# A change to a kernel

A Trainium2 kernel in raw Bass for eight cores. Each change is traced through the code before it is run; then its result is given, and at the end why.

## The inputs

From the reference program:

~~~python
D_MODEL = 1024
BATCH = 32
SEQ = 2048
DEPTH = 2
GRID_W = 64
CTX_LEN = 256
D_MIX = D_MODEL
EPS = 1e-6
HEAD_DIM = 64
ATT_HEADS = 8
ATT_KV_HEADS = 2
ATT_GROUP = ATT_HEADS // ATT_KV_HEADS
ATT_WIDTH = ATT_HEADS * HEAD_DIM
WINDOW = 128
ATT_BLOCK = 128
ROPE_BASE = 10000.0
GLA_HEADS = 4
GLA_DV = 64
GLA_DK = 32
GLA_WIDTH = GLA_HEADS * GLA_DV
GLA_GATE_RANK = 16
GLA_GATE_NORM = 16.0
GLA_CHUNK = 64
CONV_WIDTH = D_MIX - ATT_WIDTH - GLA_WIDTH
CONV_K = 3
N_EXPERTS = 16
N_GROUPS = 4
EXPERTS_PER_GROUP = N_EXPERTS // N_GROUPS
TOP_K = 2
D_EXPERT = D_MODEL // 2
IN_SIZES = (ATT_WIDTH, ATT_KV_HEADS * HEAD_DIM, ATT_KV_HEADS * HEAD_DIM,
            GLA_HEADS * GLA_DK, GLA_HEADS * GLA_DK, GLA_WIDTH, GLA_WIDTH, GLA_GATE_RANK, GLA_GATE_RANK,
            CONV_WIDTH, CONV_WIDTH, CONV_WIDTH)
N_IN = sum(IN_SIZES)
kernel_name = 'hybrid_dit_swa_gla_shortconv_grouped_moe'
def setup_inputs(seed: int = 0) -> dict:
    key = jax.random.key(seed)
    ks = jax.random.split(key, 22)
    def nrm(k, shape, scale):
        return jax.random.normal(k, shape, jnp.float32) * scale
    return {
        'x': nrm(ks[0], (BATCH, SEQ, D_MODEL), 1.0),
        'c': nrm(ks[1], (BATCH, D_MODEL), 1.0),
        'ctx': nrm(ks[2], (BATCH, CTX_LEN, D_MODEL), 1.0),
        'c_ctx': nrm(ks[3], (D_MODEL,), 1.0),
        'w_ada': nrm(ks[4], (DEPTH, D_MODEL, 6 * D_MODEL), 0.3 * D_MODEL ** -0.5),
        'b_ada': nrm(ks[5], (DEPTH, 6 * D_MODEL), 0.05),
        'norm_mix_g': 1.0 + nrm(ks[6], (DEPTH, D_MODEL), 0.05),
        'norm_ffn_g': 1.0 + nrm(ks[7], (DEPTH, D_MODEL), 0.05),
        'w_in': nrm(ks[8], (DEPTH, D_MODEL, N_IN), D_MODEL ** -0.5),
        'q_norm_g': 1.0 + nrm(ks[9], (DEPTH, HEAD_DIM), 0.05),
        'k_norm_g': 1.0 + nrm(ks[10], (DEPTH, HEAD_DIM), 0.05),
        'attn_sink': nrm(ks[11], (DEPTH, ATT_HEADS), 0.5),
        'gla_gate_w': nrm(ks[12], (DEPTH, 2, GLA_GATE_RANK, GLA_HEADS * GLA_DK), GLA_GATE_RANK ** -0.5),
        'gla_gate_b': nrm(ks[13], (DEPTH, 2, GLA_HEADS * GLA_DK), 0.1),
        'gla_norm_g': 1.0 + nrm(ks[14], (DEPTH, GLA_DV), 0.05),
        'conv_w': nrm(ks[15], (DEPTH, CONV_K, CONV_WIDTH), CONV_K ** -0.5),
        'w_out': nrm(ks[16], (DEPTH, D_MIX, D_MODEL), D_MIX ** -0.5),
        'w_router': nrm(ks[17], (D_MODEL, N_EXPERTS), D_MODEL ** -0.5),
        'b_router': nrm(ks[18], (N_EXPERTS,), 0.01),
        'w_gate_e': nrm(ks[19], (DEPTH, N_EXPERTS, D_MODEL, D_EXPERT), D_MODEL ** -0.5),
        'w_up_e': nrm(ks[20], (DEPTH, N_EXPERTS, D_MODEL, D_EXPERT), D_MODEL ** -0.5),
        'w_down_e': nrm(ks[21], (DEPTH, N_EXPERTS, D_EXPERT, D_MODEL), D_EXPERT ** -0.5),
    }
~~~

## The kernel

This version passes the check below. Parts that the changes do not touch are left out, as marked.

~~~python
import contextlib
import numpy as np
import concourse.bass as bass
import concourse.mybir as mybir
from concourse.bass_utils import run_bass_kernel_spmd
F32 = mybir.dt.float32
BF16 = mybir.dt.bfloat16
I32 = mybir.dt.int32
AF = mybir.ActivationFunctionType
ALU = mybir.AluOpType
AX = mybir.AxisListType
NCORES = 8
NB = 4
D = 1024
S = 2048
L = 256
T = L + S
NT = T // 128
BLKS = [(0, 256), (256, 768), (768, 1280), (1280, 1792), (1792, 2304)]
# ... lines 20 to 25 left out
HROWS = 16 * RM + TS
# ... lines 27 to 40 left out
    for (st, n) in free[:-1]:
# ... lines 42 to 53 left out
class V:
# ... lines 55 to 60 left out
    def re(self, pat, **kw):
        return V(self.ap.rearrange(pat, **kw), self.keys, self.excl)
    def bc(self, axis, shape):
        return V(self.ap.unsqueeze(axis).to_broadcast(list(shape)), self.keys, self.excl)
# ... lines 65 to 67 left out
    def __init__(self, ap, name, G, excl=False):
        self.ap = ap
        self.name = name
        self.G = G
# ... lines 72 to 75 left out
    def all(self):
        return V(self.ap, _auto_keys(self.name, self.ap, self.G), self.excl)
def DR(ap, keys=()):
    return V(ap, keys)
# ... lines 80 to 107 left out
class Prog:
    ENGS = ("pe", "act", "dve", "pool", "sp")
    def __init__(self, nc):
# ... lines 111 to 113 left out
        self.last_w = {}
# ... lines 115 to 119 left out
        self.nseq = 0
# ... lines 121 to 123 left out
    def sbuf(self, name, shape, dtype, G=1024):
        t = self.es.enter_context(self.nc.sbuf_tensor(name, list(shape), dtype))
        return T_(t[:], name, G)
    def psum(self, name, shape, dtype=F32, G=2048):
        t = self.es.enter_context(self.nc.psum_tensor(name, list(shape), dtype))
        return T_(t[:], name, G, excl=True)
# ... lines 130 to 134 left out
    def op(self, eng, fn, reads=(), writes=(), dma_tag=None, after=None, nbytes=0):
        self.seq.append(dict(eng=eng, fn=fn, reads=tuple(reads), writes=tuple(writes), dma_tag=dma_tag,
                             after=after, nbytes=nbytes))
        self.nseq += 1
        return self.nseq - 1
    def commit(self, o):
        eng, fn, reads, writes, dma_tag = o["eng"], o["fn"], o["reads"], o["writes"], o["dma_tag"]
        idx = len(self.ops)
        rk = [k for v in reads if not v.excl for k in v.keys]
        wk = [k for v in writes for k in v.keys] + [k for v in reads if v.excl for k in v.keys]
        deps = set()
        for k in rk + wk:
            w = self.last_w.get(k)
            if w is not None:
                deps.add(w)
        for k in wk:
            r = self.readers.get(k)
            if r:
                deps.update(r.values())
        waits = []
        for d in deps:
            Dd = self.ops[d]
            if Dd["dma_tag"] is not None:
                waits.append(("dma", Dd["dma_tag"], self.tag_cum[Dd["dma_tag"]]))
            else:
                if Dd["eng"] == eng and eng == "pe":
                    continue
                Dd["flag"] = True
                waits.append(("eng", Dd["eng"], d))
        if o["after"] is not None:
            d = self.place[o["after"]]
# ... lines 166 to 170 left out
        self.ops.append(dict(eng=eng, fn=fn, waits=waits, dma_tag=dma_tag, flag=False, count=None))
        wks = set(wk)
        for k in wks:
            self.last_w[k] = idx
            self.readers[k] = {}
        for k in rk:
# ... lines 177 to 181 left out
        eng = o["eng"]
# ... lines 183 to 197 left out
    def flush(self, inorder=False):
# ... lines 199 to 208 left out
        last_w = {}
        readers = {}
        for i, o in enumerate(ops):
            rk = [k for v in o["reads"] if not v.excl for k in v.keys]
            wk = [k for v in o["writes"] for k in v.keys] + [k for v in o["reads"] if v.excl for k in v.keys]
            deps = set()
# ... lines 215 to 257 left out
        while left:
# ... lines 259 to 269 left out
            while pend[e] and pend[e][0][0] <= t:
                _, i = hpop(pend[e])
                hpush(ready[e], (-prio[i], i))
            _, i = hpop(ready[e])
            left -= 1
            free[e] = t + cost[i]
            end = free[e]
            if ops[i]["dma_tag"] is not None:
                dma_free = max(dma_free, end + 1500.0) + ops[i]["nbytes"] / 180.0
                end = dma_free + 500.0
# ... lines 280 to 287 left out
        self.ops.append(dict(eng=eng, fn=None, waits=[("dma", tag, self.tag_cum[tag])], dma_tag=None,
                             flag=False, count=None))
    def dma(self, eng, out, in_, tag, after=None):
        return self.op(eng, lambda e: e.dma_start(out=out.ap, in_=in_.ap), reads=[in_], writes=[out], dma_tag=tag,
                       after=after, nbytes=_nbytes(in_.ap))
    def scatter(self, dst, idx, src, tag):
        return self.op("pool", lambda e: e.indirect_dma_start(
            out=dst.ap, out_offset=bass.IndirectOffsetOnAxis(ap=idx.ap, axis=0), in_=src.ap, in_offset=None),
            reads=[src, idx], writes=[dst], dma_tag=tag, nbytes=_nbytes(src.ap))
# ... lines 297 to 300 left out
    def mm(self, out, lhsT, rhs, start=True, stop=True):
        return self.op("pe", lambda e: e.matmul(out.ap, lhsT.ap, rhs.ap, start=start, stop=stop),
                       reads=[lhsT, rhs], writes=[out])
    def transpose(self, out, in_, ident):
        return self.op("pe", lambda e: e.transpose(out.ap, in_.ap, ident.ap), reads=[in_, ident], writes=[out])
    def act(self, out, in_, func, bias=None, scale=None):
        reads = [in_]
        kw = {}
        if bias is not None:
            if isinstance(bias, V):
                reads.append(bias)
                kw["bias"] = bias.ap
            else:
                kw["bias"] = bias
        if scale is not None:
            if isinstance(scale, V):
                reads.append(scale)
                kw["scale"] = scale.ap
            else:
                kw["scale"] = scale
        return self.op("act", lambda e: e.activation(out.ap, in_.ap, func, **kw), reads=reads, writes=[out])
    def tt(self, out, a, b, op, eng="dve"):
        return self.op(eng, lambda e: e.tensor_tensor(out.ap, a.ap, b.ap, op), reads=[a, b], writes=[out])
    def ts(self, out, a, s1, op0, s2=None, op1=None, eng="dve"):
        reads = [a]
        x1 = s1
        if isinstance(s1, V):
            reads.append(s1)
            x1 = s1.ap
        x2 = s2
        if isinstance(s2, V):
            reads.append(s2)
            x2 = s2.ap
        if op1 is None:
            return self.op(eng, lambda e: e.tensor_scalar(out.ap, a.ap, x1, None, op0), reads=reads, writes=[out])
        return self.op(eng, lambda e: e.tensor_scalar(out.ap, a.ap, x1, x2, op0, op1), reads=reads, writes=[out])
    def stt(self, out, a, s, b, op0, op1, eng="dve"):
        reads = [a, b]
        x = s
        if isinstance(s, V):
            reads.append(s)
            x = s.ap
        return self.op(eng, lambda e: e.scalar_tensor_tensor(out.ap, a.ap, x, b.ap, op0, op1),
                       reads=reads, writes=[out])
    def copy(self, out, in_, eng="dve"):
# ... lines 346 to 348 left out
    def memset(self, out, val, eng="dve"):
        return self.op(eng, lambda e: e.memset(out.ap, val), reads=[], writes=[out])
    def reduce(self, out, in_, op, eng="dve"):
# ... lines 352 to 398 left out
class Ring:
    def __init__(self, items):
        self.items = items
        self.i = 0
    def next(self):
        x = self.items[self.i % len(self.items)]
        self.i += 1
        return x
class Arena:
    def __init__(self, P, name, nbytes, G=1024):
        self.t = P.es.enter_context(P.nc.sbuf_tensor(name, [128, nbytes // 2], BF16))
        self.name = name
        self.G = G
        self.nbytes = nbytes
    def view(self, off, shape, dtype, parts=128):
        n = 1
        for s in shape:
            n *= s
        nb = n * _dsize(dtype)
        assert off % 4 == 0 and off + nb <= self.nbytes, (off, nb, self.nbytes)
        ap = self.t[0:parts, off // 2:(off + nb) // 2]
        if dtype != BF16:
            ap = ap.bitcast(dtype)
        if len(shape) == 2:
            ap = ap.rearrange("p (a b) -> p a b", a=shape[0])
        elif len(shape) == 3:
            ap = ap.rearrange("p (a b c) -> p a b c", a=shape[0], b=shape[1])
        elif len(shape) == 4:
            ap = ap.rearrange("p (a b c d) -> p a b c d", a=shape[0], b=shape[1], c=shape[2])
        return T_(ap, self.name, self.G)
class Sub:
# ... lines 430 to 433 left out
    def view(self, off, shape, dtype, parts=128):
        n = 1
        for s in shape:
            n *= s
        assert off + n * _dsize(dtype) <= self.nbytes, (off, shape)
        return self.arena.view(self.base + off, shape, dtype, parts)
class Alloc:
    def __init__(self, arena, base, limit):
        self.arena = arena
        self.at = base
        self.limit = limit
    def __call__(self, shape, dtype, align=32):
        n = _dsize(dtype)
        for s in shape:
            n *= s
        n = (n + align - 1) // align * align
        v = self.arena.view(self.at, shape, dtype)
# ... lines 451 to 457 stand in the diff
    def din(name, shape, dt=F32):
        return nc.dram_tensor(name, list(shape), dt, kind="ExternalInput").ap()
    def dint(name, shape, dt):
        return nc.dram_tensor(name, list(shape), dt, kind="Internal").ap()
    xT_d = din("xT", [nb, 128, 8, T])
# ... lines 463 to 469 left out
    cos_d = din("cosT", [128, T])
    sin_d = din("sinT", [128, T])
# ... lines 472 to 488 left out
    tab_d = dint("tab", [HROWS, 1], I32)
# ... lines 490 to 495 left out
    cosb_d = dint("cosb", [128, T], BF16)
    sinb_d = dint("sinb", [128, T], BF16)
    BIG = Arena(P, "BIG", BIGB, G=256)
    HT = BIG.view(0, [8, T], BF16)
    YT0 = 36864
    YTA = BIG.view(YT0, [4, T], BF16)
    YTG = BIG.view(YT0 + 18432, [NT, 2, 128], BF16)
    OF = BIG.view(YT0 + 18432, [NT, 256], BF16)
    YTC = BIG.view(YT0 + 27648, [2, T], BF16)
    R0 = 73728
    IDENT = P.sbuf("IDENT", [128, 128], F32)
    CB16 = P.sbuf("CB16", [128, 8, 128], BF16, G=256)
    (C_ONES, C_LINC, C_USTR, C_UINC, C_LSTR, C_PERM, C_BD64, C_IDB) = range(8)
    SEL = P.sbuf("SEL", [128, 128], BF16)
    SELM = P.sbuf("SELM", [128, 4], F32)
    HMASK = P.sbuf("HMASK", [128, 8], F32)
    HM4 = P.sbuf("HM4", [128, 4], BF16)
    BDM = P.sbuf("BDM", [128, 256], BF16)
    MOD = P.sbuf("MOD", [128, 2, 48, 5], F32, G=64)
    GS = P.sbuf("GS", [128, 2, 2, 8, 5], F32, G=64)
    GN = P.sbuf("GN", [128, 2, 2, 8], F32, G=64)
    BADA = P.sbuf("BADA", [128, 2, 48], F32, G=64)
    CT = P.sbuf("CT", [128, 8, 5], F32)
    SC = P.sbuf("SC", [128, 8, 5], F32)
    QKG = P.sbuf("QKG", [128, 2, 2], F32)
    CW = P.sbuf("CW", [128, 2, 2, 3], F32)
    GNG = P.sbuf("GNG", [128, 2, 64], F32)
    WR32 = P.sbuf("WR32", [128, 8, 16], F32)
    BRT = P.sbuf("BRT", [128, 16], F32, G=64)
    SKE = P.sbuf("SKE", [128, 16], F32, G=64)
    ESK = P.sbuf("ESK", [128, 2, 512], BF16)
    GWB = P.sbuf("GWB", [128, 2, 256], BF16)
    NT0 = nb * NT
    POS = P.sbuf("POS", [128, 2, NT0], I32, G=64)
    POSF = P.sbuf("POSF", [128, 2, NT0], F32, G=64)
    POSY = P.sbuf("POSY", [128, 2, NT0], I32, G=64)
    GATE = P.sbuf("GATE", [128, 2, NT0], F32, G=64)
    BASE = P.sbuf("BASE", [128, 17], F32)
    IDX = P.sbuf("IDX", [128, 2, 51], I32, G=512)
    RC = P.sbuf("RC", [128, 452], F32)
    TOK = P.sbuf("TOK", [128, NT0], I32)
    K512, I17, I51, R51 = RC[:, 0:18], RC[:, 18:35], RC[:, 35:86], RC[:, 86:137]
    PCOL, W4, BINIT, TRI = RC[:, 137:138], RC[:, 138:142], RC[:, 142:159], RC[:, 160:449]
    PS = [P.psum("PS%d" % i, [128, 512], F32) for i in range(8)]
    PSH = [T_(PS[i].ap.bitcast(BF16), "PS%d" % i, 2048, excl=True) for i in range(8)]
# ... lines 541 to 546 left out
    P.dma("sp", HMASK.all(), DR(cst_d[:, 8, 0:8]), "c0")
    P.dma("pool", HM4.all(), DR(cst_d[:, 8, 2:6]), "c1")
# ... lines 549 to 559 left out
    P.dma("pool", TOK.all(), DR(tok_d[:, 0:NT0]), "c1")
    P.dma("pool", GWB.all(), DR(gw_d), "c1")
    P.flush()
    def precast(l, after=None):
        P.dma("pool", DR(wtmb_d[l], [("wtmb", l)]), DR(wtm_d[l]), "pt%d" % l, after=after)
        for n in (6, 7, 8, 11, 13, 9, 12, 14, 10, 0, 1, 4, 2, 3, 5):
            P.dma("pool", DR(wfmb_d[l, n], [("wfmb", l, n)]), DR(wfm_d[l, n].rearrange("p a b -> p (a b)")),
# ... lines 567 to 575 stand in the diff
                   [("tab0",)] + [("tab", c, k) for c in range(NT0) for k in range(2)]), ZT.all(), "c2")
    P.act(SKE.all(), SKE.all(), AF.Exp)
    P.act(SC.all(), CT.all(), AF.Exp, scale=-1.0)
    P.ts(SC.all(), SC.all(), 1.0, ALU.add)
# ... lines 580 to 592 stand in the diff
            if n in (15, 39):
                s = 0 if n == 15 else 1
                for c in range(8):
                    P.ts(GS[:, l, s, c, :], MOD[:, l, (3 * s + 1) * 8 + c, :], 1.0, ALU.add,
                         GN[:, l, s, c:c + 1], ALU.mult)
    def modv(l, kind, c, row):
        return MOD[:, l, kind * 8 + c, row:row + 1]
    casts = []
    cast_tags = Ring(["pc0", "pc1"])
    def queue_casts(l):
        for e in range(NEXP):
            r = slice(e * 128, (e + 1) * 128)
# ... lines 605 to 607 left out
    def emit_cast(after=None):
        if casts:
            o, i, key = casts.pop(0)
            P.dma("pool", DR(o, [key]), DR(i.rearrange("p a b -> p (a b)")), cast_tags.next(), after=after)
    A = Alloc(BIG, R0, BIGB)
    XB = [A([8, 512], F32) for _ in range(2)]
    WOUT = A([8, 1024], BF16)
    HF = Ring([A([512], F32) for _ in range(2)])
    TMW = Ring([A([512], F32) for _ in range(2)])
    H2 = A([8, 512], BF16)
    HK = Ring([(A([1024], BF16), "hk%d" % k) for k in range(2)])
    SQW = Ring([A([2, 512], BF16) for _ in range(2)])
    RSW = A([512], F32)
# ... lines 621 to 634 stand in the diff
        P.gather(ya.all(), DR(ys_d, ykeys), POSY[:, 0, c:c + 1], ta)
        P.gather(yb.all(), DR(ys_d, ykeys), POSY[:, 1, c:c + 1], tb)
        P.act(ya.all(), ya.all(), AF.Identity, scale=GATE[:, 0, c:c + 1], bias=0.0)
        P.stt(ya.all(), yb.all(), GATE[:, 1, c:c + 1], ya.all(), ALU.mult, ALU.add)
        return ya
# ... lines 640 to 643 left out
    def norm1(l, j, ykeys):
# ... lines 645 to 647 left out
        for hb in range(9):
            t0 = hb * 256
            row = 4 if hb == 0 else j
            x = XN[hb % 2]
            if l > 0:
                yas = [gather_y(j * NT + 2 * hb + q, YA, YB, ykeys) for q in range(2)]
                for c in range(8):
                    ps = tp.next()
                    for q in range(2):
                        P.transpose(ps[:, q * 128:(q + 1) * 128], yas[q][:, c * 128:(c + 1) * 128], IDENT.all())
                    P.stt(x[:, c, :], ps[:, 0:256], modv(l - 1, 5, c, row), x[:, c, :], ALU.mult, ALU.add)
                P.dma("sp", DR(xs_d[j, :, :, t0:t0 + 256], [("xs", j, hb)]), x.all(), "xns%d" % (hb % 2))
            for h in range(2):
                P.act(SQN[:, 4 * h:4 * h + 4, :], x[:, 4 * h:4 * h + 4, :], AF.Square)
            for c in range(8):
# ... lines 663 to 672 stand in the diff
        t0, t1 = BLKS[bi]
        src = xT_d if l == 0 else xs_d
        for c in range(0, 8, 2):
            P.dma("sp", XB[bi % 2][:, c:c + 2, 0:t1 - t0],
                  DR(src[j, :, c:c + 2, t0:t1], [("xs", j, h) for h in range(t0 // 256, t1 // 256)] if l else []),
                  "xb%d%d" % (bi % 2, c))
    def w_stage(l, j, blks, tiles):
        projps = Ring([PS[0], PS[1]])
        P.dma("sp", WOUT.all().re("p a b -> p (a b)"), DR(woutb_d[l], [("woutb", l)]), "wo")
        def part_a(bi):
            t0, t1 = BLKS[bi]
            n = t1 - t0
            row = 4 if bi == 0 else j
            x = XB[bi % 2]
            for d in range(8):
                ps = projps.next()
                for k in range(8):
                    if k < 4:
                        y = YTA[:, k, t0:t1]
                    elif k < 6:
                        y = YTG[:, t0 // 128:t1 // 128, k - 4, :]
                    else:
                        y = YTC[:, k - 6, t0:t1]
                    o = ps[:, 0:n]
# ... lines 697 to 702 left out
        def part_b(bi):
            t0, t1 = BLKS[bi]
            n = t1 - t0
            row = 4 if bi == 0 else j
# ... lines 707 to 714 left out
            for c in range(8):
                tm = TMW.next()
                hf = HF.next()
                P.stt(tm[:, 0:n], x[:, c, 0:n], GS[:, l, 1, c, row:row + 1], RSW[:, 0:n], ALU.mult, ALU.mult)
                P.act(H2[:, c, 0:n], tm[:, 0:n], AF.Identity, bias=modv(l, 3, c, row), scale=1.0)
                P.ts(hf[:, 0:n], tm[:, 0:n], modv(l, 3, c, row), ALU.add)
                P.mm(PS[3][0:16, 0:n], WR32[:, c, :], hf[:, 0:n], start=(c == 0), stop=(c == 7))
# ... lines 722 to 725 left out
            o = (t0 // 128) * 16
            P.tt(RT[0][:, o:o + nq * 16].re("p (q e) -> p q e", e=16),
                 PS[3][:, 0:nq * 16].re("p (q e) -> p q e", e=16), BRT.all().bc(1, [128, nq, 16]), ALU.add)
            for q in range(nq):
                i = t0 // 128 + q
# ... lines 731 to 734 left out
                r0 = (j * NT + i) * 128
                P.dma("sp", DR(hs_d[r0:r0 + 128, :], [("hs", j * NT + i)]), hk.all(), tag)
        w_load(l, j, blks[0])
        w_load(l, j, blks[1])
        part_a(blks[0])
        for n, bi in enumerate(blks):
            if n + 1 < len(blks):
                part_a(blks[n + 1])
# ... lines 743 to 749 stand in the diff
        n = nt * 16
        lo = i0 * 16
        def tk(k):
            return RT[k][:, lo:lo + n]
        def v3(x):
# ... lines 755 to 759 left out
        LG, EX, OH1, OH2, TA, TB = (tk(k) for k in range(6))
# ... lines 761 to 765 left out
        def first_max(oh, v, m):
            P.reduce(m, v4(v), ALU.max)
            P.tt(v4(TA), v4(v), m.bc(2, [128, ng, 4]), ALU.is_equal)
            P.tt(v4(TA), v4(TA), W4.bc(1, [128, ng, 4]), ALU.mult)
            P.reduce(GT_, v4(TA), ALU.max)
            P.tt(v4(oh), v4(TA), GT_.bc(2, [128, ng, 4]), ALU.is_equal)
        P.reduce(S1, v3(LG), ALU.max)
        P.tt(v3(EX), v3(LG), S1.bc(2, [128, nt, 16]), ALU.subtract)
# ... lines 774 to 785 left out
        P.tt(q3, t3, S2.bc(2, [128, nt, 4]), ALU.is_equal)
        P.tt(v4(OH1), v4(OH1), GQ_.bc(2, [128, ng, 4]), ALU.mult)
        P.tt(v4(OH2), v4(OH2), GQ_.bc(2, [128, ng, 4]), ALU.mult)
        ohb = OHB[:, lo:lo + n]
        P.tt(ohb, OH1, OH2, ALU.add)
        P.mm(PS[0][:, 0:n], cst(C_LSTR), ohb)
        P.mm(PS[1][:, 0:n], cst(C_ONES), ohb)
# ... lines 793 to 798 left out
        c0 = j * NT + i0
        P.tt(GATE[:, 0, c0:c0 + nt], S1, S3, ALU.mult)
        P.tt(GATE[:, 1, c0:c0 + nt], S2, S3, ALU.mult)
        for q in range(nt):
            qs = slice(q * 16, (q + 1) * 16)
            P.tt(TA[:, qs], PS[0][:, qs], BASE[:, 0:16], ALU.add)
            P.tt(BASE[:, 0:16], PS[1][:, qs], BASE[:, 0:16], ALU.add)
        for k, oh in ((0, OH1), (1, OH2)):
            P.tt(TB, oh, TA, ALU.mult)
            P.reduce(POSF[:, k, c0:c0 + nt], v3(TB), ALU.add)
            P.copy(POS[:, k, c0:c0 + nt], POSF[:, k, c0:c0 + nt])
        for i in tiles:
            c = j * NT + i
# ... lines 812 to 858 stand in the diff
        return w
    def proj(w, bi, ps):
        t0, t1 = BLKS[bi]
        for k in range(8):
            P.mm(ps[:, 0:t1 - t0], w[:, k, :], HT[:, k, t0:t1], start=(k == 0), stop=(k == 7))
        return ps[:, 0:t1 - t0]
    def gla_thread(l, j, with_ctx_out):
        pr = Ring(PS[0:4])
        P.dma("sp", WTM.all(), DR(wtmb_d[l, :, :, 0:512], [("wtmb", l)]), "wtm")
# ... lines 868 to 870 left out
        w8 = load_wfm(l, 8, WFM1)
        for i in range(NT):
            ps = pr.next()
            for k in range(8):
                P.mm(ps.all(), HT[:, k, i * 128:(i + 1) * 128], WTM[:, k, :], start=(k == 0), stop=(k == 7))
            P.copy(VX[:, i, 1:4:2, :], ps[:, 0:128].re("p (a c) -> p a c", a=2), eng="act")
            P.copy(KV[:, i, :], ps[:, 128:512], eng="dve")
        w6 = load_wfm(l, 6, WFM1)
        tsl = [slice(t0 // 128, t1 // 128) for t0, t1 in BLKS]
        for bi in range(5):
            p = proj(w8, bi, pr.next())
            P.act(GLW[:, tsl[bi], :], p.re("p (a b) -> p a b", b=128), AF.Identity, bias=HMASK[:, 6:7], scale=1.0)
# ... lines 883 to 898 left out
        st = {}
# ... lines 900 to 902 left out
        st["sbf"] = sb0
        def geo(n):
# ... lines 905 to 907 left out
            return (lo, hi), dirs, slice(lo, hi + 1, hi - lo)
        def stage_b1(n):
            tl, dirs, sl = geo(n)
            for s in range(2):
                d = dirs[s]
                g = GALL[:, tl[s], d * 128:(d + 1) * 128]
                Mcum, Msuf = (C_LINC, C_USTR) if d == 0 else (C_UINC, C_LSTR)
                P.mm(PS[2][:, s * 256:s * 256 + 128], g, cst(Mcum))
                P.mm(PS[2][:, s * 256 + 128:s * 256 + 256], cst(Msuf), g)
            eb = EBS.next()
            p3 = PS[2].all().re("p (s c) -> p s c", s=2)
            P.act(eb.all(), p3, AF.Exp, scale=-1.0 / 16.0)
            need = with_ctx_out or n >= 2
            if need:
                P.act(ENB.all(), p3[:, :, 0:128], AF.Exp, scale=1.0 / 16.0)
            st[n] = [eb]
        def stage_b2(n):
# ... lines 925 to 948 stand in the diff
                P.stt(S32[:, d, :], S32[:, d, :], eb[:, s, tcol:tcol + 1], PS[2][:, s * 256:(s + 1) * 256],
                      ALU.mult, ALU.add)
            if need:
                for s in range(2):
                    Mmask = C_LINC if dirs[s] == 0 else C_USTR
                    P.tt(ATM[:, s, :, :], PS[s].all().re("p (h q) -> p h q", h=4),
                         cst(Mmask).bc(1, [128, 4, 128]), ALU.mult)
            sn = SBF.next()
            P.tt(sn.all(), S32.all(), BDM.all().bc(1, [128, 2, 256]), ALU.mult)
            st["old"] = st["sbf"]
            st["sbf"] = sn
        def stage_c2(n):
# ... lines 961 to 967 stand in the diff
                P.mm(PS[3][:, s * 256:(s + 1) * 256], qb[:, s, :], old[:, dirs[s], :], start=True, stop=False)
                for h in range(4):
                    P.mm(PS[3][:, s * 256 + h * 64:s * 256 + (h + 1) * 64], ATM[:, s, h, :],
                         KV[:, tl[s], 128 + h * 64:128 + (h + 1) * 64], start=False, stop=(h == 3))
            o3 = PS[3].all().re("p (s c) -> p s c", s=2)
            if not final:
                P.copy(OF[:, sl, :], o3, eng="act")
                return
            for s in range(2):
                for k in range(8):
                    P.mm(PS[0][:, s * 256:(s + 1) * 256], HT[:, k, tl[s] * 128:(tl[s] + 1) * 128], WRG[:, k, :],
                         start=(k == 0), stop=(k == 7))
# ... lines 980 to 986 stand in the diff
            P.reduce(ssh, q4, ALU.add)
            P.act(OER.all(), OER.all(), AF.Ln, bias=1.0, scale=1.0)
            P.act(ssh, ssh, AF.Ln, bias=EPS, scale=1.0 / 64)
            P.act(ssh, ssh, AF.Exp, scale=-0.5)
            P.act(OER.all(), OER.all(), AF.Exp, scale=-1.0)
            P.tt(o4, o4, ssh.bc(2, [128, 8, 64]), ALU.mult)
            P.tt(o4, o4, GNG[:, l, :].bc(1, [128, 8, 64]), ALU.mult)
            P.tt(OER.all(), OER.all(), r3, ALU.mult)
            P.tt(YBG.all(), OSUM.all(), OER.all(), ALU.mult)
# ... lines 996 to 999 left out
            P.copy(OF[:, sl, :], PSH[1][:, 0:512].re("p (s c) -> p s c", s=2), eng="act")
        stage_b1(0)
        stage_b2(0)
        for n in range(NT):
            stage_c1(n)
            if n + 1 < NT:
# ... lines 1006 to 1008 left out
    def conv_part(l, j, blks):
        pr = Ring(PS[4:8])
        a0 = BLKS[blks[0]][0]
        segs = [(a, b) for a, b in ((0, L), (L, T)) if b > a0]
        for cc in range(2):
            w = load_wfm(l, 11 + cc, WFM2)
            w2 = load_wfm(l, 13 + cc, WFM2)
            w3 = load_wfm(l, 9 + cc, WFM2)
            for bi in blks:
                t0, t1 = BLKS[bi]
                P.copy(CC[:, t0:t1], proj(w, bi, pr.next()), eng="act")
            for bi in blks:
                t0, t1 = BLKS[bi]
                P.tt(CC[:, t0:t1], proj(w2, bi, pr.next()), CC[:, t0:t1], ALU.mult)
            for (a, b) in segs:
                P.ts(ACC[:, a:b], CC[:, a:b], CW[:, l, cc, 1:2], ALU.mult)
                P.stt(ACC[:, a + 1:b], CC[:, a:b - 1], CW[:, l, cc, 0:1], ACC[:, a + 1:b], ALU.mult, ALU.add)
                P.stt(ACC[:, a:b - 1], CC[:, a + 1:b], CW[:, l, cc, 2:3], ACC[:, a:b - 1], ALU.mult, ALU.add)
            for bi in blks:
# ... lines 1028 to 1034 stand in the diff
        def s1(it):
            which, bi = it
            if which not in wcur:
                wcur[which] = load_wfm(l, which, WFM2)
            ps = proj(wcur[which], bi, pr.next())
            n = BLKS[bi][1] - BLKS[bi][0]
            sqb = SQB.next()
            P.act(sqb[:, 0:n], ps, AF.Square)
            st[it] = [ps, sqb]
        def s2(it):
            which, bi = it
            n = BLKS[bi][1] - BLKS[bi][0]
            ps, sqb = st[it]
            ssp = PS[6]
            rq = RQ.next()
            qn = QN.next()
            g = 1 if which >= 4 else 0
            P.mm(ssp[:, 0:n], cst(C_BD64), sqb[:, 0:n])
            P.act(rq[:, 0:n], ssp[:, 0:n], AF.Ln, bias=EPS, scale=1.0 / 64)
            P.act(rq[:, 0:n], rq[:, 0:n], AF.Exp, scale=-0.5)
            P.stt(qn[:, 0:n], ps, QKG[:, l, g:g + 1], rq[:, 0:n], ALU.mult, ALU.mult)
            st[it] = qn
        def s3(it):
            which, bi = it
            t0, t1 = BLKS[bi]
            n = t1 - t0
# ... lines 1061 to 1077 stand in the diff
            if 0 <= n_ - 1 < len(items):
# ... lines 1079 to 1087 stand in the diff
            keys = [(0, None), (1, None)]
            if i >= 2:
                if i - 1 >= 2:
                    keys.append((i - 1, C_UINC))
                keys.append((i, None))
                if i + 1 < NT:
                    keys.append((i + 1, C_LINC))
            for ki, (kt, msk) in enumerate(keys):
                its.append((i, kt, msk, ki == 0, ki == len(keys) - 1))
        def q_of(i):
            return YTA[:, 2 * kv:2 * kv + 2, i * 128:(i + 1) * 128]
        def scores(it):
            i, kt, msk, first, lastk = it
# ... lines 1101 to 1107 stand in the diff
        for n_, it in enumerate(its):
            i, kt, msk, first, lastk = it
            s = s_next
            if n_ + 1 < len(its):
                s_next = scores(its[n_ + 1])
# ... lines 1113 to 1119 stand in the diff
                     cst(msk).bc(1, [128, 4, 128]), ALU.mult)
            vx = VX[:, kt, :, :].re("p a b -> p (a b)")
            c0 = 128 * kv
            P.mm(num[:, 0:256], vx[:, c0 + 64:c0 + 192], ex[:, 0:256], start=False, stop=False)
            P.mm(num[:, 256:512], vx[:, c0:c0 + 128], ex[:, 256:512], start=False, stop=lastk)
            if lastk:
                rd = RD.next()
                P.act(rd[0:64, :], num[64:128, 0:256], AF.Ln)
                P.act(rd[64:128, :], num[0:64, 256:512], AF.Ln)
                P.act(rd.all(), rd.all(), AF.Exp, scale=-1.0)
                for par in range(2):
                    ps_ = slice(par * 64, (par + 1) * 64)
                    P.tt(YTA[ps_, 2 * kv:2 * kv + 2, i * 128:(i + 1) * 128],
                         num[ps_, par * 256:(par + 1) * 256].re("p (c q) -> p c q", c=2),
                         rd[ps_, :].re("p (c q) -> p c q", c=2), ALU.mult)
    def att_thread(l, j, with_ctx_out):
        blks = allb if with_ctx_out else latb
        P.dma("sp", COS.all(), DR(cosb_d, [("cosb",)]), "tab_c")
        P.dma("sp", SIN.all(), DR(sinb_d, [("sinb",)]), "tab_s")
        def some_casts(n):
# ... lines 1140 to 1158 stand in the diff
        LO = H2[:, 1, :]
        for kv in range(2):
            for a in range(2):
                for b in range(2):
                    idx = 8 * l + 4 * kv + 2 * b + a
# ... lines 1164 to 1166 left out
            for a in range(2):
                sl = slice(a * 256, (a + 1) * 256)
                P.ts(ESK[:, kv, sl], HI[:, sl], SELM[:, 2 * a:2 * a + 1], ALU.mult)
                P.stt(ESK[:, kv, sl], LO[:, sl], SELM[:, 2 * a + 1:2 * a + 2], ESK[:, kv, sl], ALU.mult, ALU.add)
    def tile_list(ntl):
        A = Alloc(BIG, R0, BIGB)
# ... lines 1173 to 1175 left out
        BIGT = A([2 * NT0 * 15], F32)
        STEP = A([15], F32)
        TP = A([2 * NT0], F32)
        P.tt(CNT.all(), BASE.all(), BINIT, ALU.subtract)
        t3 = BIGT[:, 0:306].re("p (e k) -> p e k", e=17)
        P.tt(t3, CNT.all().bc(2, [128, 17, 18]), K512.bc(1, [128, 17, 18]), ALU.is_gt)
# ... lines 1182 to 1208 left out
        A = Alloc(BIG, 0, BIGB)
# ... lines 1210 to 1292 left out
    def final_combine(ykeys):
        A = Alloc(BIG, 0, BIGB)
# ... lines 1295 to 1300 left out
        def load(n):
            j, bi = items[n]
            x, k = XF.next()
            t0, t1 = BLKS[bi]
# ... lines 1305 to 1308 left out
        for n, (j, bi) in enumerate(items):
            t0, t1 = BLKS[bi]
            yas = [gather_y(j * NT + t0 // 128 + q, YAF, YBF, ykeys) for q in range(4)]
            x, k = xs.pop(n)
            for c in range(8):
                ps = tp.next()
                for q, ya in enumerate(yas):
                    P.transpose(ps[:, q * 128:(q + 1) * 128], ya[:, c * 128:(c + 1) * 128], IDENT.all())
                P.stt(x[:, c, :], ps.all(), modv(nlayers - 1, 5, c, j), x[:, c, :], ALU.mult, ALU.add)
            if n + 2 < len(items):
                load(n + 2)
            P.dma("sp", DR(out_d[j, :, :, t0 - L:t1 - L]), x.all(), "xout%d" % k)
# ... lines 1321 to 1324 left out
    ntls = [(2 * nb * n - 16) // TS + 16 for n in (T, S)]
    for l in range(nlayers):
        last = l == nlayers - 1
        blks = latb if last else allb
        tiles = list(range(2 if last else 0, NT))
        yk = [("y", i) for i in range(ntls[l - 1])] if l else []
        queue_casts(l)
# ... lines 1332 to 1338 stand in the diff
        for j in range(nb):
            gla_thread(l, j, not last)
            att_thread(l, j, not last)
            w_stage(l, j, blks, tiles)
            if l == 0:
                rest = [(0, n) for n in range(40, 48)] + [(k, n) for k in range(1, nlayers) for n in range(48)]
                per = -(-len(rest) // nb)
                for k, n in rest[j * per:(j + 1) * per]:
                    ada(k, [n], [WA2[n % 2]], [PS[5 + n % 2]])
            if j + 1 < nb:
# ... lines 1349 to 1353 left out
        moe_phase(l, ntls[l], [("hs", j * NT + i) for j in range(nb) for i in tiles],
                  [("tab", j * NT + i, k) for j in range(nb) for i in tiles for k in range(2)] + [("tab0",)])
        P.flush(inorder=True)
# ... lines 1357 to 1476 left out
def _prep_core(inp, b0, nb):
# ... lines 1478 to 1482 left out
    cc = np.asarray(inp["c"], dtype=np.float32)[b0:b0 + nb]
# ... lines 1484 to 1504 left out
~~~

## The check

Each version is built for the chip and then run in the instruction-level simulator with its race detector on. The run must end, and the outputs must be finite and agree with the reference within bounds. A version can fail by a data race, a semaphore race, a deadlock, NaN or inf, wrong values, a read of memory that it has not written, or a refusal by the build. The simulator fills memory that was never written with NaN and refuses most reads of bytes that still belong to an earlier tile. The race detector takes semaphore waits and drains, with what follows from them, as order. Queue order serves between TensorE's matmuls and transposes, except in the row-tile case below; on another engine it does not order a compute instruction's write after an earlier compute instruction's read, whatever the distance. It also counts as data races, when nothing orders them, two engines on one PSUM bank and 32-partition quadrant, reads included; two matmuls from different row tiles of one tiling mode into one bank and quadrant; and two Pool instructions in which different Q7 cores both read or both write the same 16 partitions, the cores being counted from each operand's start partition. A wait on an engine's compute instruction covers its earlier compute instructions. Most reads of SBUF or PSUM bytes last written under another tensor's name are refused, padding included.

## Change 1, to the kernel above

~~~diff
--- before.py
+++ after.py
@@ -451,7 +451,7 @@
         self.at += n
         assert self.at <= self.limit, (self.at, self.limit)
         return v
-BIGB = 196096
+BIGB = 195072
 def build_program(nb=NB, nlayers=2):
     nc = bass.Bass("TRN2", target_bir_lowering=False)
     P = Prog(nc)
@@ -567,9 +567,6 @@
                   ("pr%d" % n) if l == 0 else "prx", after=after)
         P.dma("pool", DR(woutb_d[l], [("woutb", l)]), DR(wout_d[l].rearrange("p a b -> p (a b)")), "pw%d" % l,
               after=after)
-    precast(0)
-    P.dma("pool", DR(cosb_d, [("cosb",)]), DR(cos_d), "pcs")
-    P.dma("pool", DR(sinb_d, [("sinb",)]), DR(sin_d), "pcs")
     ZT = BIG.view(YT0 + 28672, [HROWS // 128], I32)
     P.memset(ZT.all(), 0)
     P.dma("sp", DR(tab_d.rearrange("(p n) d -> p (n d)", p=128),
@@ -580,13 +577,18 @@
     P.recip(SC.all(), SC.all())
     P.tt(SC.all(), SC.all(), CT.all(), ALU.mult)
     WA = [(BIG.view(YT0 + i * 4096, [8, 128], F32), "wa%d" % i) for i in range(7)]
-    def ada(l, chunks, bufs, banks):
+    def ada(l, chunks, bufs, banks, cast_at=None):
         war = Ring(bufs)
         pr = Ring(banks)
         for n in chunks:
             w, tag = war.next()
             P.dma("sp", w.all(), DR(wada_d[l, n]), tag)
             ps = pr.next()
+            if n == cast_at:
+                k0 = P.nseq - 1 - 3
+                precast(0, k0)
+                P.dma("pool", DR(cosb_d, [("cosb",)]), DR(cos_d), "pcs", after=k0)
+                P.dma("pool", DR(sinb_d, [("sinb",)]), DR(sin_d), "pcs", after=k0)
             for k in range(8):
                 P.mm(ps[:, 0:5], w[:, k, :], SC[:, k, :], start=(k == 0), stop=(k == 7))
             P.act(MOD[:, l, n, :], ps[:, 0:5], AF.Identity, bias=BADA[:, l, n:n + 1], scale=1.0)
@@ -621,14 +623,16 @@
     LGT = RSW
     RT = [A([288], F32) for _ in range(6)] + [A([72], F32) for _ in range(5)] + [A([NT], F32) for _ in range(3)]
     OHB = A([288], BF16)
+    assert A.at <= BIGB - 33792
+    A.at = BIGB - 33792
     XN = [A([8, 256], F32) for _ in range(2)]
+    YAO = A.at
     YA = Ring([(A([1024], F32), "ya%d" % k) for k in range(2)])
     YBO = A.at
     YB = Ring([(A([1024], F32), "yb%d" % k) for k in range(2)])
-    WA2 = [(BIG.view(YBO - 8192 + k * 4096, [8, 128], F32), "wy%d" % k) for k in range(2)]
+    WA2 = [(BIG.view(YAO + k * 4096, [8, 128], F32), "wy%d" % k) for k in range(2)]
     SQN = BIG.view(YBO, [8, 256], BF16)
     RSN = A([256], F32)
-    TMN = Ring([A([256], F32) for _ in range(2)])
     def gather_y(c, yar, ybr, ykeys):
         ya, ta = yar.next()
         yb, tb = ybr.next()
@@ -663,10 +667,12 @@
                 P.mm(PS[4][:, 0:256], cst(C_ONES), SQN[:, c, :], start=(c == 0), stop=(c == 7))
             P.act(RSN.all(), PS[4][:, 0:256], AF.Ln, bias=EPS, scale=1.0 / D)
             P.act(RSN.all(), RSN.all(), AF.Exp, scale=-0.5)
-            for c in range(8):
-                tm = TMN.next()
-                P.stt(tm.all(), x[:, c, :], GS[:, l, 0, c, row:row + 1], RSN.all(), ALU.mult, ALU.mult)
-                P.act(HT[:, c, t0:t0 + 256], tm.all(), AF.Identity, bias=modv(l, 0, c, row), scale=1.0)
+            for h in range(2):
+                hs = slice(4 * h, 4 * h + 4)
+                P.tt(x[:, hs, :], x[:, hs, :], RSN.all().bc(1, [128, 4, 256]), ALU.mult)
+                for c in range(4 * h, 4 * h + 4):
+                    P.act(HT[:, c, t0:t0 + 256], x[:, c, :], AF.Identity, bias=modv(l, 0, c, row),
+                          scale=GS[:, l, 0, c, row:row + 1])
             if hb + 2 < 9:
                 n1_load(l, j, hb + 2)
     def w_load(l, j, bi):
@@ -743,7 +749,9 @@
             part_b(bi)
             if n + 2 < len(blks):
                 w_load(l, j, blks[n + 2])
-        route(l, j, tiles)
+            if j == nb - 1 and n == len(blks) - 3:
+                route(l, j, [i for i in tiles if i * 128 < BLKS[bi][1]])
+        route(l, j, [i for i in tiles if i * 128 >= BLKS[blks[-3]][1]] if j == nb - 1 else tiles)
     def route(l, j, tiles):
         nt = len(tiles)
         i0 = tiles[0]
@@ -812,47 +820,60 @@
             for k in range(2):
                 P.scatter(DR(tab_d, [("tab", c, k)]), POS[:, k, c:c + 1], TOK[:, c:c + 1], "tab%d" % k)
     A = Alloc(BIG, R0, BIGB)
+    COS = A([T], BF16)
+    SIN = A([T], BF16)
+    CC = BIG.view(R0, [T], F32)
+    a2 = A.at
+    SQB = Ring([A([512], BF16) for _ in range(2)])
+    QN = Ring([A([512], BF16) for _ in range(2)])
+    RQ = Ring([A([512], F32) for _ in range(2)])
+    TQ1 = A([512], F32)
+    TQ2 = A([512], F32)
+    KN = A([512], BF16)
+    end = A.at
+    A.at = a2
+    ACC = A([T], F32)
+    A.at = a2
+    EX0 = Ring([A([512], BF16) for _ in range(4)])
+    RD0 = Ring([A([256], F32) for _ in range(2)])
+    A.at = end
+    WFM1 = Ring([(A([8, 128], BF16), "wfa%d" % k) for k in range(2)])
+    WFM2 = Ring([(A([8, 128], BF16), "wfb%d" % k) for k in range(2)])
+    KM = [A([2, T], BF16) for _ in range(2)]
+    g1 = A.at
+    GALL = A([NT, 256], BF16)
+    g2 = A.at
+    GLW = A([NT, 128], BF16)
+    E1 = Ring([A([512], F32) for _ in range(2)])
+    end = A.at
+    A.at = g2
+    SETS = Ring([(A([2, 128], BF16), A([2, 128], BF16), A([2, 4, 128], BF16)) for _ in range(2)])
+    ATM = A([2, 4, 128], BF16)
+    assert A.at <= end
+    A.at = end
     GQ = A([NT, 128], BF16)
     GK = A([NT, 128], BF16)
-    KV = A([NT, 384], BF16)
-    GALL = A([NT, 256], BF16)
     WRG = A([8, 256], BF16)
-    g2 = A.at
-    WTM = A([8, 512], BF16)
-    GLW = A([NT, 128], BF16)
-    E1 = Ring([A([512], F32) for _ in range(2)])
-    A.at = g2
-    EBS = Ring([A([2, 256], F32) for _ in range(2)])
     ENB = A([2, 128], F32)
-    KBF = A([2, 128], BF16)
-    SETS = Ring([(A([2, 128], BF16), A([2, 128], BF16), A([2, 4, 128], BF16)) for _ in range(2)])
-    ATM = A([2, 4, 128], BF16)
     S32 = A([2, 256], F32)
     SBF = Ring([A([2, 256], BF16) for _ in range(2)])
-    OSUM = A([2, 256], F32)
-    OSQ = A([2, 256], F32)
     OER = A([2, 256], F32)
     YBG = A([2, 256], BF16)
     SSH = A([2, 4], F32)
-    COS = A([T], BF16)
-    SIN = A([T], BF16)
+    KBF = Ring([P.sbuf("KBF%d" % k, [128, 2, 128], BF16, G=512) for k in range(2)])
+    KV = A([NT, 384], BF16)
     VX = A([NT, 5, 64], BF16)
-    WFM1 = Ring([(A([8, 128], BF16), "wfa%d" % k) for k in range(2)])
-    WFM2 = Ring([(A([8, 128], BF16), "wfb%d" % k) for k in range(3)])
-    KM = A([2, T], BF16)
-    a2 = A.at
-    SQB = Ring([A([512], BF16) for _ in range(2)])
-    QN = Ring([A([512], BF16) for _ in range(2)])
-    KN = Ring([A([512], BF16) for _ in range(2)])
-    RQ = Ring([A([512], F32) for _ in range(2)])
-    TQ1 = Ring([A([512], F32) for _ in range(2)])
-    TQ2 = Ring([A([512], F32) for _ in range(2)])
-    A.at = a2
-    CC = A([T], F32)
-    ACC = A([T], F32)
-    A.at = a2
-    EX_ = Ring([A([512], BF16) for _ in range(4)])
-    RD = Ring([A([256], F32) for _ in range(2)])
+    wt = A.at
+    WTM = A([8, 512], BF16)
+    end = A.at
+    A.at = wt
+    EBS = Ring([A([2, 256], F32) for _ in range(2)])
+    OSUM = A([2, 256], F32)
+    OSQ = A([2, 256], F32)
+    assert A.at <= end
+    A1 = Alloc(BIG, g1, BIGB)
+    EX1 = Ring([A1([512], BF16) for _ in range(4)])
+    RD1 = Ring([A1([256], F32) for _ in range(2)])
     def load_wfm(l, ch, ring):
         w, tag = ring.next()
         P.dma("sp", w.all().re("p a b -> p (a b)"), DR(wfmb_d[l, ch], [("wfmb", l, ch)]), tag)
@@ -925,24 +946,25 @@
             tl, dirs, sl = geo(n)
             need = with_ctx_out or n >= 2
             eb = st[n][0]
-            qb, kd, kb4 = SETS.next()
+            qb, kd, qb4 = SETS.next()
+            kb = KBF.next()
             P.tt(kd.all(), KV[:, sl, 0:128], eb[:, :, 128:256], ALU.mult)
             if need:
                 P.tt(qb.all(), GQ[:, sl, :], eb[:, :, 0:128], ALU.mult)
-                P.tt(KBF.all(), GK[:, sl, :], ENB.all(), ALU.mult)
+                P.tt(kb.all(), GK[:, sl, :], ENB.all(), ALU.mult)
                 for s in range(2):
-                    P.tt(kb4[:, s, :, :], KBF[:, s, :].bc(1, [128, 4, 128]), HM4.all().bc(2, [128, 4, 128]), ALU.mult)
-            st[n] += [qb, kd, kb4]
+                    P.tt(qb4[:, s, :, :], qb[:, s, :].bc(1, [128, 4, 128]), HM4.all().bc(2, [128, 4, 128]), ALU.mult,
+                         eng="pool")
+            st[n] += [qb, kd, qb4, kb]
         def stage_c1(n):
             tl, dirs, sl = geo(n)
             need = with_ctx_out or n >= 2
-            eb, qb, kd, kb4 = st[n]
+            eb, qb, kd, qb4, kb = st[n]
             for s in range(2):
                 P.mm(PS[2][:, s * 256:(s + 1) * 256], kd[:, s, :], KV[:, tl[s], 128:384])
             if need:
                 for s in range(2):
-                    for h in range(4):
-                        P.mm(PS[s][:, h * 128:(h + 1) * 128], kb4[:, s, h, :], qb[:, s, :])
+                    P.mm(PS[s].all(), kb[:, s, :], qb4[:, s, :, :].re("p h q -> p (h q)"))
             for s in range(2):
                 d = dirs[s]
                 tcol = 127 if d == 0 else 0
@@ -961,7 +983,7 @@
             tl, dirs, sl = geo(n)
             if not (with_ctx_out or n >= 2):
                 return
-            eb, qb, kd, kb4 = st.pop(n)
+            eb, qb, kd, qb4, kb = st.pop(n)
             final = n == 1 or n >= 10
             old = st["old"]
             for s in range(2):
@@ -980,7 +1002,7 @@
             P.tt(OSUM.all(), o3, OF[:, sl, :], ALU.add)
             r3 = PS[0].all().re("p (s c) -> p s c", s=2)
             P.act(OER.all(), r3, AF.Exp, scale=-1.0)
-            P.tt(OSQ.all(), OSUM.all(), OSUM.all(), ALU.mult)
+            P.act(OSQ.all(), OSUM.all(), AF.Square)
             ssh = SSH.all().re("p s h -> p (s h)")
             q4 = OSQ.all().re("p s (h e) -> p (s h) e", h=4)
             o4 = OSUM.all().re("p s (h e) -> p (s h) e", h=4)
@@ -1028,7 +1050,7 @@
                 t0, t1 = BLKS[bi]
                 P.tt(YTC[:, cc, t0:t1], proj(w3, bi, pr.next()), ACC[:, t0:t1], ALU.mult)
     def attn_proj(l, j, kv, blks):
-        pr = Ring([PS[4], PS[5]])
+        pr = Ring(PS[4:6])
         items = [(which, bi) for which in (2 * kv, 2 * kv + 1, 4 + kv) for bi in (blks if which < 4 else range(5))]
         wcur = {}
         st = {}
@@ -1061,17 +1083,17 @@
             qn = st.pop(it)
             rtp = PS[7]
             P.mm(rtp[:, 0:n], cst(C_PERM), qn[:, 0:n])
-            t1_ = TQ1.next()
-            t2_ = TQ2.next()
+            t1_ = TQ1
+            t2_ = TQ2
             P.tt(t1_[:, 0:n], qn[:, 0:n], COS[:, t0:t1], ALU.mult)
             P.tt(t2_[:, 0:n], rtp[:, 0:n], SIN[:, t0:t1], ALU.mult)
             if which < 4:
                 P.tt(YTA[:, which, t0:t1], t1_[:, 0:n], t2_[:, 0:n], ALU.add)
             else:
-                kn = KN.next()
+                kn = KN
                 P.tt(kn[:, 0:n], t1_[:, 0:n], t2_[:, 0:n], ALU.add)
-                P.ts(KM[:, 0, t0:t1], kn[:, 0:n], HMASK[:, 0:1], ALU.mult)
-                P.ts(KM[:, 1, t0:t1], kn[:, 0:n], HMASK[:, 1:2], ALU.mult)
+                P.ts(KM[kv][:, 0, t0:t1], kn[:, 0:n], HMASK[:, 0:1], ALU.mult)
+                P.ts(KM[kv][:, 1, t0:t1], kn[:, 0:n], HMASK[:, 1:2], ALU.mult)
         for n_ in range(len(items) + 2):
             if n_ < len(items):
                 s1(items[n_])
@@ -1079,9 +1101,9 @@
                 s2(items[n_ - 1])
             if 0 <= n_ - 2 < len(items):
                 s3(items[n_ - 2])
-    def attn_loop(l, j, kv, with_ctx_out):
-        stps = Ring([PS[4], PS[5]])
-        numr = Ring([PS[6], PS[7]])
+    def attn_loop(l, j, kv, with_ctx_out, ps, EX, RD):
+        stps = Ring(ps[0:2])
+        numr = Ring(ps[2:4])
         QT = YTA[:, 2 * kv:2 * kv + 2, :]
         its = []
         for i in list(range(2, NT)) + ([0, 1] if with_ctx_out else []):
@@ -1101,7 +1123,7 @@
             s = stps.next()
             for par in range(2):
                 P.mm(s[:, par * 256:(par + 1) * 256].re("p (c q) -> p c q", c=2),
-                     KM[:, par, kt * 128:(kt + 1) * 128], q_of(i))
+                     KM[kv][:, par, kt * 128:(kt + 1) * 128], q_of(i))
             return s
         num = None
         s_next = scores(its[0])
@@ -1113,7 +1135,7 @@
             if first:
                 num = numr.next()
                 P.mm(num.all(), SEL.all(), ESK[:, kv, :], start=True, stop=False)
-            ex = EX_.next()
+            ex = EX.next()
             P.act(ex.all(), s.all(), AF.Exp, scale=0.125)
             if msk is not None:
                 P.tt(ex.all().re("p (h q) -> p h q", h=4), ex.all().re("p (h q) -> p h q", h=4),
@@ -1140,19 +1162,18 @@
             k = P.nseq - 1
             for _ in range(n):
                 emit_cast(k)
-        conv_part(l, j, blks)
-        some_casts(4)
         attn_proj(l, j, 0, blks)
         k0 = P.nseq - 1
-        some_casts(2)
+        some_casts(3)
         if l + 1 < nlayers and j == nb // 2:
             precast(l + 1, k0)
-        attn_loop(l, j, 0, with_ctx_out)
-        some_casts(2)
         attn_proj(l, j, 1, blks)
-        some_casts(2)
-        attn_loop(l, j, 1, with_ctx_out)
-        some_casts(2)
+        some_casts(3)
+        attn_loop(l, j, 0, with_ctx_out, PS[4:8], EX0, RD0)
+        some_casts(3)
+        conv_part(l, j, blks)
+        some_casts(3)
+        attn_loop(l, j, 1, with_ctx_out, PS[0:4], EX1, RD1)
     def sink_setup(l):
         E32 = XB[0][:, 0, :]
         HI = H2[:, 0, :]
@@ -1332,7 +1353,7 @@
         P.copy(BASE.all(), BINIT)
         sink_setup(l)
         if l == 0:
-            ada(0, range(16), WA, [PS[0], PS[1]])
+            ada(0, range(16), WA, [PS[0], PS[1]], 8)
         norm1(l, 0, yk)
         if l == 0:
             ada(0, range(16, 40), WA, [PS[0], PS[1]])
~~~

### Trace

1. The hunks in diff order.
- `BIGB` goes from 196096 to 195072. It sizes the `BIG` arena and is the limit of every `Alloc(BIG, R0, BIGB)`.
- The early `precast(0)` and the cos/sin casts move into `ada` behind `cast_at`, with `after=k0`.
- The w-stage allocator is jumped to `BIGB - 33792`. `WA2` moves to `YAO` and `TMN` goes.
- `norm1` scales x in place and folds GS into the activation.
- `route` for the last j is split in two.
- The layer allocator is reordered with new overlays: `CC` over COS/SIN, `ACC` and `EX0` over `a2`, `SETS`/`ATM` over `GLW`/`E1`, `EBS`/`OSUM`/`OSQ` over `WTM`, and `EX1` over `GALL`. `KM` becomes two buffers. `KBF` becomes two separate SBUF tensors.
- The GLA head mask moves from the k side to the q side and runs on Pool. The scores become one 512-column matmul per s.
- The OSQ square moves to ACT.
- Attention takes per-kv `KM`, banks and rings. Both projections come first, the loop for kv=1 uses `PS[0:4]`, and `conv_part` sits between the two loops.
- `ada(0, range(16), ..., 8)` triggers the casts at chunk 8.

2. Does the smaller `BIGB` still hold the w-stage allocator? It starts at R0 = 73728.
- XB takes 2 x 16384 = 32768, WOUT 16384, HF 4096, TMW 4096, H2 8192, HK 4096, SQW 4096 and RSW 2048, which is 75776 in all. The cursor is at 149504.
- RT takes 6 x 1152 + 5 x 288 + 3 x 96 = 8640 (72 bytes round up to 96), and OHB takes 576. The cursor is at 158720.
- `assert A.at <= BIGB - 33792` compares 158720 with 161280 and holds.
- From 161280, XN takes 16384, YA 8192, YB 8192 and RSN 1024, which is 33792. The cursor ends at exactly 195072, and `self.at <= self.limit` holds with equality.
- `WA2` at YAO covers 8192 bytes, the two YA slots.

3. Are the casts in `ada` well ordered? At n = 8 the DMA has just been queued, so `P.nseq - 1` is that DMA. Chunk 7 contributed its DMA, eight matmuls and the act, so three back is a matmul of chunk 7, provided the act was its last op. The index names an earlier op, so `after` does not point forward. `wfmb`, `cosb` and `sinb` are still written under their keys before `gla_thread` and `att_thread` read them. This closes.

4. Does the layer allocator still fit? The total is close, so it is added in bytes with NT = 18 and T = 2304.
- COS 4608 and SIN 4608: 73728 → 82944 = a2. `CC` covers 73728 to 82944, exactly those two.
- SQB 2048, QN 2048, RQ 4096, TQ1 2048, TQ2 2048 and KN 1024 make 13312: end = 96256. ACC (9216) and EX0 + RD0 (4096 + 2048) lie below this, and `A.at = end` restores it.
- WFM1 4096 and WFM2 4096: 104448.
- KM, 2 x (2 x 2304 x 2 = 9216) = 18432: 122880 = g1.
- GALL, 18 x 512 = 9216: 132096 = g2.
- GLW 4608 and E1 4096: 140800 = end.
- The overlay at g2 is SETS 2 x 3072 = 6144 and ATM 2048, reaching 140288. `assert A.at <= end` holds and the cursor returns to 140800.
- GQ 4608: 145408. GK 4608: 150016. WRG 4096: 154112.
- ENB 1024: 155136. S32 2048: 157184. SBF 2048: 159232. OER 2048: 161280. YBG 1024: 162304. SSH 32: 162336.
- KBF is outside the arena and adds nothing here.
- KV, 18 x 768 = 13824: 176160.
- VX, 18 x 640 = 11520: 187680 = wt.
- WTM, 8 x 512 x 2 = 8192: 187680 + 8192 = 195872.

5. Is 195872 within the limit? The limit is 195072, so WTM overshoots by 800 bytes. `Alloc.__call__` first calls `self.arena.view(self.at, shape, dtype)`, which has `assert off % 4 == 0 and off + nb <= self.nbytes`. Here off + nb = 195872 and nbytes = 195072, so the assertion is raised while the program is being built. Under the former 196096 the same sum would have had 224 bytes left.

6. Could the sizes be miscounted? The former layout serves as a test.
- GQ + GK 9216, KV 13824, GALL 9216 and WRG 4096 give 36352.
- The block at g2, from EBS to SSH, is 25120, giving 61472.
- COS + SIN 9216, VX 11520, WFM1 4096, WFM2 6144, KM 9216 and the a2 group 18432 give 120096.
- 73728 + 120096 = 193824, which fits 196096, so the element sizes agree with a version that builds. `_dsize` of BF16 must be 2, since `Arena` uses `nbytes // 2` BF16 elements, and F32 is 4.
- WTM cannot be smaller, because `WTM.all()` receives `wtmb_d[l, :, :, 0:512]` for eight k. Each size in step 4 is already a multiple of 32, so alignment changes nothing.

7. The remaining places, briefly.
- The Pool `tensor_tensor` on `qb`, `HM4` and `qb4` has only SBUF operands. The Trainium skill's GPSIMD page bars Pool from PSUM, so their memory space is legal.
- `P.mm(PS[s].all(), ...)` writes 512 fp32 columns, one bank, and `qb4[:, s, :, :]` is contiguous for its rearrange.
- The masked q gives the same per-head product as the masked k, since the mask is 0/1 along the contracted partition.
- The in-place `norm1` write to x comes after the `xs` DMA's read in the tracked sequence, and the sharing is visible to the keys.
- Attention for kv=1 on `PS[0:4]` shares banks with GLA, and `excl` turns those reads into ordering keys.
- The split `route` for `allb` gives tiles up to block 2, then those from `BLKS[blks[-3]][1]` = 1280. The two parts meet with no gap.

8. Weighing. The arena overflow at `WTM = A([8, 512], BF16)` does not depend on scheduling. It occurs in `build_program` before any instruction is simulated, so it precedes any value or race question. The other places gave no fault. The forecast is that the build stops on the allocator's assertion, 800 bytes over.

Verdict before the run: the build refuses it (chance of passing: 3 in 100).

### Result

The version was refused by the build.

~~~text
AssertionError: (187680, 8192, 195072)
  line 1513, in kernel: _CACHE["nc"] = build_program(NB, 2)[0]
  line 867, in build_program: WTM = A([8, 512], BF16)
  line 450, in __call__: v = self.arena.view(self.at, shape, dtype)
  line 418, in view: assert off % 4 == 0 and off + nb <= self.nbytes, (off, nb, self.nbytes)
~~~

## Trying a fix

Steps 4 and 5 found it: the message's 187680 is the cursor `wt`, 8192 is `WTM`, and 195072 is `BIGB`, exceeded by 800 bytes. A repair can save that much without enlarging `BIGB`. `YBG` is 1024 bytes and is first needed after the reduction of `OSQ`, so it can reuse those bytes.

~~~diff
--- before.py
+++ after.py
@@ -859,5 +859,4 @@
     SBF = Ring([A([2, 256], BF16) for _ in range(2)])
     OER = A([2, 256], F32)
-    YBG = A([2, 256], BF16)
     SSH = A([2, 4], F32)
     KBF = Ring([P.sbuf("KBF%d" % k, [128, 2, 128], BF16, G=512) for k in range(2)])
@@ -870,5 +869,7 @@
     EBS = Ring([A([2, 256], F32) for _ in range(2)])
     OSUM = A([2, 256], F32)
+    OSQO = A.at
     OSQ = A([2, 256], F32)
+    YBG = BIG.view(OSQO, [2, 256], BF16)
     assert A.at <= end
     A1 = Alloc(BIG, g1, BIGB)
~~~

`wt` falls to 186656 and `WTM` ends at 194848, 224 bytes below the limit; its overlay ends there too. In `stage_c2`, `OSQ` is reduced before `YBG` is written, and both views carry keys of `BIG`, so the reuse is ordered, also against the next square. The left-out lines likely only read `YBG` for the transposes. The main risk is a hidden second fault, such as a left-out allocator that needs the old `BIGB`, or the new overlays and casts. Chance of passing: 82 in 100.

The patched version gave wrong values.

~~~text
output 0 (32, 2048, 1024): relative error 2.511e-01 (under 2e-2 is asked for); farthest at (19, 606, 257): -3.5605647563934326 for 1.4774218797683716
~~~

### A second try, on top of the first

The first fault is gone: the version builds and runs, and the run shows a second fault that the allocator's assertion hid. The message gives only a relative error of 2.511e-01 and the farthest element. The cause is read from the code. The change cuts `WFM2` from three buffers to two, yet `conv_part` calls `load_wfm` for `w`, `w2` and `w3` before any projection. The third `next()` returns the buffer of `w`, so chunk `9 + cc` overwrites chunk `11 + cc` before `proj(w, bi, ...)` reads it. The tracked keys order these accesses faithfully, so no race appears, and `CC` is built from the wrong weights. A repair can load `w3` after the last use of `w`. Restoring a third buffer needs 2048 bytes where 224 are left.

~~~diff
--- before.py
+++ after.py
@@ -1037,8 +1037,8 @@
             w = load_wfm(l, 11 + cc, WFM2)
             w2 = load_wfm(l, 13 + cc, WFM2)
-            w3 = load_wfm(l, 9 + cc, WFM2)
             for bi in blks:
                 t0, t1 = BLKS[bi]
                 P.copy(CC[:, t0:t1], proj(w, bi, pr.next()), eng="act")
+            w3 = load_wfm(l, 9 + cc, WFM2)
             for bi in blks:
                 t0, t1 = BLKS[bi]
~~~

The load of `w3` now follows every projection with `w`, while `w2` keeps the other buffer until the second loop. For the next `cc`, `w` takes the buffer of `w2` and `w2` that of `w3`, both already read. `attn_proj` uses each weight only in `s1`, before the next load. No byte is added. What remains is the chance of another value fault, in the split `route` or in a line left out. Chance of passing: 91 in 100.

The patched version passed the check.

The run confirms both repairs together: the program builds and its values agree with the reference in the simulator; it was not run on a chip. The patch cures both faults. In exchange, `w3` is loaded only after the `proj(w, ...)` loop, and the next `OSQ` square waits for the last reads of `YBG`. The split `route` and the Pool masking passed with the rest, but no run tested them alone.

## Why change 1 failed

The first rule is the code's own: every view of `BIG` must end within `BIGB`, as the assertion in `Arena.view` demands. Before the change the layer allocator ended at 193824 under a limit of 196096, so its lines had room.

The second rule belongs to `Ring`: `next()` hands out its slots in turn and checks nothing, so with two slots a third load reuses the first one. The tracked keys follow program order. They make the read wait for the later load, which is orderly and delivers the wrong weights. Three slots for three loads protected `conv_part` before.

On a chip. The build refuses this version, so no program exists and nothing reaches a chip.

The trace in hindsight. Steps 4 and 5 decided the build's refusal. Step 6's recount of the old layout, 193824, also holds. One step is false: step 8's "The other places gave no fault". `WFM2` has two slots, and the three `load_wfm` calls of `conv_part` stood before its first `proj`; the second run gave wrong values, and the patched version, which moves the load of `w3`, passed. Step 3's proviso, "provided the act was its last op", holds for chunk 7, because the printed lines after the act add ops only under `if n in (15, 39):`. Step 7's shared-bank closing rested on the builder's keys, whose code is partly left out; the patched version passed with those banks shared. Step 7 did not examine the reuse of `WFM2`, and the first build reached no instruction that could test it.

To carry over. When a change shrinks an arena and reorders its overlays, add every allocation in bytes up to the last one and compare with the new limit; count separately any buffer moved outside the arena. When it shrinks a ring, count at each user how many of its buffers are taken before the first one is read for the last time.
